# Expert up-projection reordered: the two up matrices run one after the other, with loads, semaphores and the Silu start rearranged to match

A Trainium2 kernel in raw Bass, reviewed for correctness before it was run.

## The reference

~~~python
import math
import jax, jax.numpy as jnp
from jax import lax
import numpy as np
D_MODEL = 1024
BATCH = 1
SEQ = 512
DEPTH = 1
HEAD_DIM = 64
SB_HEADS = 8
SB_WIDTH = SB_HEADS * HEAD_DIM
RW_HEADS = 8
RW_WIDTH = RW_HEADS * HEAD_DIM
DECAY_LORA = 64
ICLR_LORA = 64
GATE_LORA = 160
N_BRANCHES = 2
SHIFT_WIDTH = 3 * RW_WIDTH + DECAY_LORA + ICLR_LORA + GATE_LORA
IN_COLS = 3 * SB_WIDTH + SHIFT_WIDTH + N_BRANCHES * D_MODEL
N_GROUPS = 4
EXPERTS_PER_GROUP = 8
N_EXPERTS = N_GROUPS * EXPERTS_PER_GROUP
TOP_K_IN_GROUP = 2
D_EXPERT = 512
Q_BLOCK = 128
NORM_EPS = 1e-6
GN_EPS = 64e-5
L2_EPS = 1e-12
kernel_name = 'hybrid_stickbreak_rwkv7_hmoe_block'
def rmsnorm(x, g):
    xf = x.astype(jnp.float32)
    inv = lax.rsqrt(jnp.mean(xf * xf, axis=-1, keepdims=True) + NORM_EPS)
    return (xf * inv).astype(x.dtype) * g
def stick_breaking_attention(q, k, v):
    seq_len = q.shape[2]
    scale = 1.0 / math.sqrt(q.shape[-1])
    outs = []
    for i in range(seq_len // Q_BLOCK):
        q0 = i * Q_BLOCK
        n_keys = q0 + Q_BLOCK
        qb = q[:, :, q0:n_keys].astype(jnp.float32)
        kb = k[:, :, :n_keys].astype(jnp.float32)
        vb = v[:, :, :n_keys].astype(jnp.float32)
        z = jnp.einsum('bhqd,bhkd->bhqk', qb, kb) * scale
        t_idx = q0 + jnp.arange(Q_BLOCK)[:, None]
        s_idx = jnp.arange(n_keys)[None, :]
        strict = s_idx < t_idx
        log_keep = jnp.where(strict, jax.nn.log_sigmoid(-z), 0.0)
        later = lax.cumsum(log_keep, axis=3, reverse=True) - log_keep
        att = jnp.where(strict, jnp.exp(jax.nn.log_sigmoid(z) + later), 0.0)
        outs.append(jnp.einsum('bhqk,bhkd->bhqd', att, vb).astype(v.dtype))
    return jnp.concatenate(outs, axis=2)
def token_shift(p, mu):
    prev = jnp.pad(p[:, :-1], ((0, 0), (1, 0), (0, 0)))
    return p + mu * (prev - p)
def rwkv7_time_mix(cols, shift_mu, w0, w_decay_up, a0, w_iclr_up, w_gate_up, k_k, k_a, r_k, lnx_w, lnx_b):
    b, s, _ = cols.shape
    xs = token_shift(cols, shift_mu)
    r, k, v, wd, ad, gd = jnp.split(
        xs, [RW_WIDTH, 2 * RW_WIDTH, 3 * RW_WIDTH, 3 * RW_WIDTH + DECAY_LORA,
             3 * RW_WIDTH + DECAY_LORA + ICLR_LORA], axis=-1)
    w = -jax.nn.softplus(-(w0 + jnp.tanh(wd) @ w_decay_up)) - 0.5
    decay = jnp.exp(-jnp.exp(w.astype(jnp.float32)))
    a = jax.nn.sigmoid(a0 + ad @ w_iclr_up)
    g = jax.nn.sigmoid(gd) @ w_gate_up
    kk = k * k_k
    k = k * (1.0 + (a - 1.0) * k_a)
    def heads(t):
        return t.astype(jnp.float32).reshape(b, s, RW_HEADS, HEAD_DIM)
    r_h, k_h, v_h, a_h, kk_h, dec_h = heads(r), heads(k), heads(v), heads(a), heads(kk), heads(decay)
    kk_h = kk_h / jnp.maximum(jnp.sqrt(jnp.sum(kk_h * kk_h, axis=-1, keepdims=True)), L2_EPS)
    vec_a = -kk_h
    vec_b = kk_h * a_h
    def step(state, inp):
        r_t, dec_t, k_t, v_t, a_t, b_t = inp
        sa = jnp.einsum('bhvk,bhk->bhv', state, a_t)
        state = (state * dec_t[:, :, None, :] + sa[..., None] * b_t[:, :, None, :]
                 + v_t[..., None] * k_t[:, :, None, :])
        return state, jnp.einsum('bhvk,bhk->bhv', state, r_t)
    tm = lambda t: jnp.moveaxis(t, 1, 0)
    state0 = jnp.zeros((b, RW_HEADS, HEAD_DIM, HEAD_DIM), jnp.float32)
    _, y = lax.scan(step, state0, (tm(r_h), tm(dec_h), tm(k_h), tm(v_h), tm(vec_a), tm(vec_b)))
    y = jnp.moveaxis(y, 0, 1)
    mean = jnp.mean(y, axis=-1, keepdims=True)
    var = jnp.mean(jnp.square(y - mean), axis=-1, keepdims=True)
    yn = ((y - mean) * lax.rsqrt(var + GN_EPS)).reshape(b, s, RW_WIDTH)
    yn = yn * lnx_w.astype(jnp.float32) + lnx_b.astype(jnp.float32)
    bonus = jnp.sum(r_h * k_h * r_k.astype(jnp.float32), axis=-1, keepdims=True) * v_h
    out = (yn + bonus.reshape(b, s, RW_WIDTH)) * g.astype(jnp.float32)
    return out.astype(cols.dtype)
def hybrid_mixer(h, w_in, gate_bias, shift_mu, w0, w_decay_up, a0, w_iclr_up, w_gate_up,
                 k_k, k_a, r_k, lnx_w, lnx_b, w_o_sb, w_o_rw, w_out):
    b, s, _ = h.shape
    p = h @ w_in
    q, k, v, rw_cols, gate_logits = jnp.split(
        p, [SB_WIDTH, 2 * SB_WIDTH, 3 * SB_WIDTH, 3 * SB_WIDTH + SHIFT_WIDTH], axis=-1)
    to_bhsd = lambda t: t.reshape(b, s, SB_HEADS, HEAD_DIM).transpose(0, 2, 1, 3)
    y_sb = stick_breaking_attention(to_bhsd(q), to_bhsd(k), to_bhsd(v))
    y_sb = y_sb.transpose(0, 2, 1, 3).reshape(b, s, SB_WIDTH)
    y_rw = rwkv7_time_mix(rw_cols, shift_mu, w0, w_decay_up, a0, w_iclr_up, w_gate_up,
                          k_k, k_a, r_k, lnx_w, lnx_b)
    gates = jax.nn.sigmoid(gate_logits + gate_bias)
    g_sb, g_rw = jnp.split(gates, 2, axis=-1)
    merged = g_sb * (y_sb @ w_o_sb) + g_rw * (y_rw @ w_o_rw)
    return merged @ w_out
def hierarchical_moe(h, w_group, w_router, w_up1, w_up3, w_down):
    b, s, d = h.shape
    t = h.reshape(b * s, d)
    n = t.shape[0]
    group_logits = (t @ w_group).astype(jnp.float32)
    group_prob = jax.nn.softmax(group_logits, axis=-1)
    group_sel = jnp.argmax(group_logits, axis=-1)
    group_w = jnp.max(group_prob, axis=-1, keepdims=True)
    expert_logits = (t @ w_router).astype(jnp.float32).reshape(n, N_GROUPS, EXPERTS_PER_GROUP)
    in_group = jnp.einsum('nge,ng->ne', expert_logits, jax.nn.one_hot(group_sel, N_GROUPS, dtype=jnp.float32))
    top_p, top_i = lax.top_k(jax.nn.softmax(in_group, axis=-1), TOP_K_IN_GROUP)
    top_p = top_p / jnp.sum(top_p, axis=-1, keepdims=True)
    expert_ids = group_sel[:, None] * EXPERTS_PER_GROUP + top_i
    combine = jnp.sum(jax.nn.one_hot(expert_ids, N_EXPERTS, dtype=jnp.float32)
                      * (group_w * top_p)[..., None], axis=1).astype(t.dtype)
    y = jnp.zeros_like(t)
    for e in range(N_EXPERTS):
        hid = jax.nn.silu(t @ w_up1[e]) * (t @ w_up3[e])
        y = y + combine[:, e:e + 1] * (hid @ w_down[e])
    return y.reshape(b, s, d)
def setup_inputs(seed: int = 0) -> dict:
    key = jax.random.key(seed)
    ks = jax.random.split(key, 32)
    f32 = jnp.float32
    L = DEPTH
    def nrm(k, shape, scale):
        return jax.random.normal(k, shape, f32) * scale
    return {
        'x': nrm(ks[0], (BATCH, SEQ, D_MODEL), 1.0),
        'c': nrm(ks[1], (BATCH, D_MODEL), 1.0),
        'w_mod': nrm(ks[2], (L, D_MODEL, 6 * D_MODEL), 0.5 * D_MODEL ** -0.5),
        'b_mod': nrm(ks[3], (L, 6 * D_MODEL), 0.01),
        'norm_gains': 1.0 + nrm(ks[4], (L, 4, D_MODEL), 0.02),
        'w_in': nrm(ks[5], (L, D_MODEL, IN_COLS), D_MODEL ** -0.5),
        'gate_bias': nrm(ks[6], (L, N_BRANCHES * D_MODEL), 0.01),
        'shift_mu': jax.random.uniform(ks[7], (L, SHIFT_WIDTH), f32),
        'w0': nrm(ks[8], (L, RW_WIDTH), 0.5),
        'w_decay_up': nrm(ks[9], (L, DECAY_LORA, RW_WIDTH), 0.5 * DECAY_LORA ** -0.5),
        'a0': nrm(ks[10], (L, RW_WIDTH), 0.1),
        'w_iclr_up': nrm(ks[11], (L, ICLR_LORA, RW_WIDTH), ICLR_LORA ** -0.5),
        'w_gate_up': nrm(ks[12], (L, GATE_LORA, RW_WIDTH), GATE_LORA ** -0.5),
        'k_k': 0.85 + nrm(ks[13], (L, RW_WIDTH), 0.05),
        'k_a': 1.0 + nrm(ks[14], (L, RW_WIDTH), 0.05),
        'r_k': nrm(ks[15], (L, RW_HEADS, HEAD_DIM), 0.1),
        'lnx_w': 1.0 + nrm(ks[16], (L, RW_WIDTH), 0.02),
        'lnx_b': nrm(ks[17], (L, RW_WIDTH), 0.01),
        'w_o_sb': nrm(ks[18], (L, SB_WIDTH, D_MODEL), SB_WIDTH ** -0.5),
        'w_o_rw': nrm(ks[19], (L, RW_WIDTH, D_MODEL), RW_WIDTH ** -0.5),
        'w_out': nrm(ks[20], (L, D_MODEL, D_MODEL), D_MODEL ** -0.5),
        'w_group': nrm(ks[21], (L, D_MODEL, N_GROUPS), D_MODEL ** -0.5),
        'w_router': nrm(ks[22], (L, D_MODEL, N_EXPERTS), D_MODEL ** -0.5),
        'w_up1': nrm(ks[23], (L, N_EXPERTS, D_MODEL, D_EXPERT), D_MODEL ** -0.5),
        'w_up3': nrm(ks[24], (L, N_EXPERTS, D_MODEL, D_EXPERT), D_MODEL ** -0.5),
        'w_down': nrm(ks[25], (L, N_EXPERTS, D_EXPERT, D_MODEL), D_EXPERT ** -0.5),
    }
def reference(x, c, w_mod, b_mod, norm_gains, w_in, gate_bias, shift_mu, w0, w_decay_up, a0,
              w_iclr_up, w_gate_up, k_k, k_a, r_k, lnx_w, lnx_b, w_o_sb, w_o_rw, w_out,
              w_group, w_router, w_up1, w_up3, w_down):
    for l in range(DEPTH):
        mod = jax.nn.silu(c) @ w_mod[l] + b_mod[l]
        sh1, sc1, gt1, sh2, sc2, gt2 = [m[:, None, :] for m in jnp.split(mod, 6, axis=-1)]
        h = rmsnorm(x, norm_gains[l, 0]) * (1.0 + sc1) + sh1
        y = hybrid_mixer(h, w_in[l], gate_bias[l], shift_mu[l], w0[l], w_decay_up[l], a0[l],
                         w_iclr_up[l], w_gate_up[l], k_k[l], k_a[l], r_k[l], lnx_w[l], lnx_b[l],
                         w_o_sb[l], w_o_rw[l], w_out[l])
        x = x + gt1 * rmsnorm(y, norm_gains[l, 1])
        h = rmsnorm(x, norm_gains[l, 2]) * (1.0 + sc2) + sh2
        y = hierarchical_moe(h, w_group[l], w_router[l], w_up1[l], w_up3[l], w_down[l])
        x = x + gt2 * rmsnorm(y, norm_gains[l, 3])
    return x
_drawn_inputs = setup_inputs
def setup_inputs(seed=0):
    import zlib
    import numpy as np
    out = dict(_drawn_inputs(seed))
    spreads = {}
    factors = {'gate_bias': 7.372, 'k_k': 4.407, 'lnx_w': 3.122, 'lnx_b': 8.0}
    for name, (base, spread) in spreads.items():
        noise = np.random.default_rng([zlib.crc32(name.encode()), seed]).standard_normal(out[name].shape)
        drawn = base * np.exp(spread * noise) if base else spread * noise
        out[name] = __import__('jax').numpy.asarray(drawn.astype(out[name].dtype))
    for name, factor in factors.items():
        out[name] = (out[name] * factor).astype(out[name].dtype)
    return out
~~~

## The kernel before

This version passed the check below.

Parts that the change does not touch are left out, as marked.

~~~python
from contextlib import ExitStack
import numpy as np
import concourse.bass as bass
from concourse import mybir
F32 = mybir.dt.float32
F32R = mybir.dt.float32r
I32 = mybir.dt.int32
ALU = mybir.AluOpType
ACT = mybir.ActivationFunctionType
AX = mybir.AxisListType.X
P = 128
T = 512
D = 1024
KD = D // P
NT = T // P
W = 512
FT = W // P
HD = 64
NH = 8
C = 64
NCH = T // C
E = 32
EG = 8
NG = 4
CAP = 64
NSET = 3
LOOPED = 30
MAXO = 18
LAST = LOOPED + MAXO
MAXB = LAST + E - LOOPED
NOWHERE = 4096
DECAY = float(np.exp(-0.5))
BIG = 1e30
COL_Q, COL_K, COL_V = 0, W, 2 * W
COL_RW = 3 * W
COL_LORA = COL_RW + 3 * W
N_LORA = 288
COL_GATE = COL_LORA + N_LORA
OFF = [0, 512, 1024, 896]
WID = [T - P * j for j in range(NT)]
ZW = 1280
# ... lines 42 to 44 left out
CONST = {}
# ... lines 46 to 49 left out
NCONST = _at
NEARLY = CONST["ntri"][0]
_rows = [("mu", 15), ("w0", 4), ("a0", 4), ("kk", 4), ("ka", 4), ("rk", 4), ("lnw", 4), ("lnb", 4), ("gb", 16),
         ("bl", 32), ("gl", 24)]
NROW = sum(w for _, w in _rows)
_pw = _rows + [("c", 8), ("bmod", 16), ("g0", 8), ("silc", 8), ("omka", 4), ("A1", 8), ("SH1", 8), ("ss", 16), ("rs", 16),
               ("modc", 32)]
PAR = {}
# ... lines 58 to 61 left out
NPAR = _at
# ... lines 63 to 91 left out
def build(nc, x, c, w_mod, b_mod, gains, w_in, gate_bias, shift_mu, w0, w_decay_up, a0, w_iclr_up, w_gate_up,
# ... lines 93 to 95 left out
    with ctx:
        def sb(name, shape, dt=F32):
            return ctx.enter_context(nc.sbuf_tensor(name, shape, dt))
        def sem(name):
            return ctx.enter_context(nc.semaphore(name))
        h2_dram = nc.dram_tensor("h2_rows", [T, D], F32, kind="Internal").ap()
        mod_dram = nc.dram_tensor("late_rows", [4, D], F32, kind="Internal").ap()
# ... lines 103 to 105 left out
        with (nc.sbuf_tensor("results", [P, D], F32R) as yo, nc.sbuf_tensor("key_rows", [P, 2, T], F32) as key_rows,
              nc.sbuf_tensor("key_diagonals", [P, 2, NT, P], F32) as key_diag):
            pass
        h_lo_first = sb("h_lower_first", [P, 6, T], F32R)
        with (nc.sbuf_tensor("w_upper", [P, 3, KD, P], F32R) as w_hi, nc.sbuf_tensor("h_lower_last", [P, 2, T], F32R) as h_lo_last,
              nc.sbuf_tensor("w_lower1", [P, 4096], F32R) as w_lo1, nc.sbuf_tensor("w_lower2", [P, 4096], F32R) as w_lo2,
              nc.sbuf_tensor("between0", [P, 6 * 2048], F32), nc.sbuf_tensor("wo1_lower", [P, KD, T], F32R) as wo1_lower,
              nc.sbuf_tensor("between1", [P, 7 * 2048], F32), nc.sbuf_tensor("h_upper", [P, KD, T], F32R) as h_hi):
            pass
        with nc.sbuf_tensor("m_lower", [P, KD, T], F32R) as m_lower:
            pass
        with (nc.sbuf_tensor("over0", [P, 4096], F32), nc.sbuf_tensor("wo0_lower", [P, KD, 512], F32R) as wo0_lower,
              nc.sbuf_tensor("over1", [P, 4096 + 1024], F32), nc.sbuf_tensor("m_upper0", [P, 2, 512], F32R) as m_upper0,
              nc.sbuf_tensor("beside_rows", [P, 2048], F32), nc.sbuf_tensor("m_upper2", [P, 4, 512], F32R) as m_upper2,
              nc.sbuf_tensor("over2", [P, 6 * 2048], F32), nc.sbuf_tensor("wo0_upper0", [P, 4, 512], F32R) as wo0_upper0,
              nc.sbuf_tensor("over3", [P, 2048], F32), nc.sbuf_tensor("wo0_upper1", [P, 4, 512], F32R) as wo0_upper1,
              nc.sbuf_tensor("over4", [P, 2048], F32), nc.sbuf_tensor("m_upper1", [P, 2, 512], F32R) as m_upper1,
              nc.sbuf_tensor("over5", [P, 3072], F32), nc.sbuf_tensor("wo1_upper", [P, KD, 512], F32R) as wo1_upper):
            pass
        with (nc.sbuf_tensor("on0", [P, 3 * 4096 + 2048], F32), nc.sbuf_tensor("orw_upper0", [P, 2, D], F32R) as orw_upper0,
              nc.sbuf_tensor("on1", [P, 6 * 2048], F32), nc.sbuf_tensor("orw_upper1", [P, 2, D], F32R) as orw_upper1,
              nc.sbuf_tensor("on2", [P, 2048], F32), nc.sbuf_tensor("y_lower", [P, FT, T], F32R) as y_lo,
              nc.sbuf_tensor("on3", [P, 3 * 2048], F32), nc.sbuf_tensor("orw_lower1", [P, 2, D], F32R) as orw_lower1):
            pass
        ring = sb("ring", [P, 3, 4096])
        with nc.sbuf_tensor("under_gates", [P, 2 * 2048], F32), nc.sbuf_tensor("gate_upper", [P, 2, KD, P], F32R) as gate_hi:
            pass
        with nc.sbuf_tensor("below", [P, 10 * 2048], F32), nc.sbuf_tensor("sp_parts", [P, 4, ZW], F32R) as sp_parts:
            pass
        with nc.sbuf_tensor("under_back", [P, 12 * 2048 + 512], F32), nc.sbuf_tensor("back", [P, NSET, T], F32R) as back:
# ... lines 136 to 140 left out
        with nc.sbuf_tensor("h_lower_kept", [P, 2, T], F32R) as h_kept:
            pass
        raw = sb("raw", [P, 2, T + 1])
        PC = sb("PC", [P, FT * NCH])
        ST = sb("ST", [P, 2, FT * HD])
        SDZ = sb("SDZ", [P, 2, FT * HD])
# ... lines 147 to 153 left out
        ps = ctx.enter_context(nc.psum_tensor("ps", [P, 8, 512], F32))
# ... lines 155 to 178 left out
        AR = S(s_AR, 2).rearrange("p (f c a t) -> p f c a t", f=FT, c=NCH, a=2)
        lora = S(s_lora, 1).rearrange("p (a t) -> p a t", a=4)
        tok = {i: arena[:, i, :].rearrange("p (c f d) -> p c f d", c=NCH, f=FT) for i in (s_Vt, s_Bt, s_Kt, s_H)}
        chk = {i: arena[:, i, :].rearrange("p (f c t) -> p f c t", f=FT, c=NCH)
               for i in (s_MT, s_X, s_XT, s_Mak, s_Mrb, s_Mrk, s_W, s_B, s_Kd)}
        eb = S(s_scr, 3)
        e_buf, l_buf = ([eb[:, ZW * i:ZW * i + ZW] for i in (j, j + 1)] for j in (0, 2))
        sp_lo, sp_hi = ([sp_parts[:, i, :] for i in (j, j + 1)] for j in (0, 2))
        z_of = [psf[:, 1536 * i:1536 * i + ZW] for i in range(2)]
        merged = ring[:, 0, :].rearrange("p (k t) -> p k t", k=KD)
        rows = S(s_rows, 2).rearrange("p (m n) -> p m n", m=4)
        x1 = S(s_x1, 2).rearrange("p (t n) -> p t n", t=NT)
# ... lines 191 to 210 left out
        erow = raw[0:3 * KD, 1, 1:P + 1]
        gates_rw = ring[:, 2, :].rearrange("p (k t) -> p k t", k=KD)
        gated = S(5, 1)[:, 0:1024].rearrange("p (b n) -> p b n", b=2)
        eset_up = [(ring[:, 0, :], ring[:, 1, :]), (S(8, 2), S(10, 2)), (S(0, 2), S(15, 2))]
        eset_down = [(ring[:, 2, 0:2048], ring[:, 2, 2048:4096]), (S(6, 1), S(7, 1)), (S(2, 1), S(5, 1))]
        hrow = [S(14, 1)[0:CAP, 0:D], S(14, 1)[0:CAP, D:2 * D], S(13, 1)[0:CAP, D:2 * D]]
        hgT = S(12, 1)[:, 0:512].rearrange("p (k s) -> p k s", k=KD)
        sil, hid, hidT = (S(13, 1)[:, 256 * i:256 * i + 256] for i in range(3))
        acc = x1
        x1_rows = [S(i)[:, 0:D] for i in (0, 1, 15, 16)]
        route2 = ST[:, :, :].rearrange("p b n -> p (b n)")
        key, w_slot, w_now, std2 = route2[:, 0:2 * NT], route2[:, 8:8 + MAXB], route2[:, 64:64 + NSET], route2[:, 72:72 + NT]
        slot_key = route2[:, 80:80 + NSET]
        selw = SAs[:, :, :].rearrange("p b n -> p (b n)")[:, 0:2 * NT * MAXB].rearrange("p (c t b) -> p c t b", c=2, t=NT)
        def two_banks(a):
            return a.rearrange("p (h n) -> p h n", h=2)
        def whole(t):
            return ps[:, FIN_BANK[t]:FIN_BANK[t] + 2, :]
        def up_pair(u, k):
            if u == 0:
                return ring[:, 0:2, 512 * k:512 * k + 512]
            q, o = k // 4, 512 * (k % 4)
            first, step = ((8, 2), (0, 15))[u - 1]
            return arena[:, first + q:first + q + step + 1:step, o:o + 512]
        row_out = raw[:, :, :].rearrange("p a n -> p (a n)")[:, 0:D]
        rsc = S(12, 1)
        selb = S(13, 1)[:, 0:2 * NT * MAXB].rearrange("p (c t b) -> p c t b", c=2, t=NT)
        ovb = S(13, 1)[:, 400:400 + MAXO * E].rearrange("p (m e) -> p m e", e=E)
        def rview(a, n, t):
            return rsc[:, a:a + n].rearrange("p (t n) -> p t n", t=t)
        fin_sq = S(2)[:, 0:D]
        silp_ready, mod_done, wr_in = sem("silp_ready"), sem("mod_done"), sem("wr_in")
        prow_zero, rows_in, rows_turned = sem("prow_zero"), sem("rows_in"), sem("rows_turned")
        consts_in, params_in, lora_in, x_in = sem("consts_in"), sem("params_in"), sem("lora_in"), sem("x_in")
        ring_in = [sem(f"place{i}_in") for i in range(7)]
        dve_chunk = sem("dve_chunk")
# ... lines 247 to 255 left out
        N_RW = len(proj_tiles)
        proj_tiles += [(name, P * f, P) for name in ("AQ", "AK") for f in range(FT)]
        N_UNITS = len(proj_tiles) + KD // 2
# ... lines 259 to 285 left out
        logit_done, gsum_ready, oh_ready, rank_done, factor_ready, table_done, route_ready = (sem(n) for n in (
            "logit_done", "gsum_ready", "oh_ready", "rank_done", "factor_ready", "table_done", "route_ready"))
        w_in_sem = [[sem(f"expert_w{m}_in{u}") for m in range(3)] for u in range(NSET)]
        up_half = sem("up_half")
        zeroed, idx_link = sem("zeroed"), sem("idx_link")
# ... lines 291 to 296 left out
        UP_BANK, DOWN_BANK = 2, 3
        BACK_BANK, FIN_BANK = (4, 6, 4, 6), (4, 6, 0, 2)
        SUMMED_BY_PE = (0, 3)
# ... lines 300 to 302 left out
        N_SMALL = 1
        FILL_ATT = 2
        X_BANK = (0, 1, 2, 3, 4, 3, 5, 6)
        LATE_BANK = (2, 3, 4, 5, 2, 3, 2, 3)
        GRAM_FILL = (1, 2)
        GR_PART = 6
        GN_BANK = (0, 1, 6, 7, 4, 5, 6, 7)
        HP_BANK = (0, 1, 6, 7)
# ... lines 311 to 317 left out
        EARLY = (0, 2, 1, 3)
# ... lines 319 to 339 left out
        GATE_HALVES = 2 * KD
        W_ROUNDED, W_SPLIT, H_SPLIT, H_ROUNDED = N_UNITS + GATE_HALVES, N_UNITS + GATE_HALVES + FT, KD // 2 + 1 + FT, KD + 2 + FT
# ... lines 342 to 345 left out
        def used_by(n):
# ... lines 347 to 350 left out
            return {"LORA": (pa_done, 3), "CK": (pa_done, 7), "CR": (pa_done, 11), "CV": (pa_done, 15), "AQ": (pa_done, 31),
                    "AK": (pa_done, 35), "AV": (pa_done, 39), "GS0": (mix_done, 2), "GS1": (mix_done, 4),
                    "GS2": (mix_done, 6), "GS3": (mix_done, 8), "OSB": (mix_done, 16), "GR0": (mix_done, 18),
                    "GR1": (mix_done, 20), "GR2": (mix_done, 22), "GR3": (mix_done, 24)}[name]
        def arrived(eng, name):
            n = chunk_names.index(name)
            eng.wait_ge(ring_in[slot_of[n]], 16 * slot_of[:n + 1].count(slot_of[n]))
        def ring_place(n):
            if slot_of[n] >= 5:
                return S({5: 6, 6: 11}[slot_of[n]], 2)
            at = {3: 4096, 4: 4096 + 2048}.get(slot_of[n], 4096 * slot_of[n])
            return ring[:, :, :].rearrange("p s n -> p (s n)")[:, at:at + chunk_table[n][2]]
        def chunk(name, k):
            return ring_place(chunk_names.index(name)).rearrange("p (k n) -> p k n", k=k)
        def unit(n):
            if n >= len(proj_tiles):
                k = 2 * (n - len(proj_tiles))
                return "AV", slice(k, k + 2), slice(0, W)
            name, a, w = proj_tiles[n]
            return name, slice(0, KD), slice(a, a + w)
        def upper(n):
            if n >= len(proj_tiles):
# ... lines 373 to 378 left out
            return place.rearrange("p (k n) -> p k n", k=KD)[:, ks, cols]
        def gate_half(i):
            n, q = i // 2, 4 * (i % 2)
            ks, cols = slice(q, q + 4), slice(P * (n % 2), P * (n % 2) + P)
            low = w_lo1[:, 2048 * (n // 2 % 2):2048 * (n // 2 % 2) + 2048].rearrange("p (k n) -> p k n", k=KD)
            return gate_hi[:, n % 2, ks, :], low[:, ks, cols], chunk(f"GR{n // 2}", KD)[:, ks, cols]
        up1 = w_up1.rearrange("o e (p k) n -> p (o e) (k n)", k=KD)
        up3 = w_up3.rearrange("o e (p k) n -> p (o e) (k n)", k=KD)
        dn = w_down.rearrange("o e (h p j) n -> p (o e) h (j n)", p=P, j=2)
        esrc = [up1, up3, dn]
        def load_expert(eng, u, m, e):
            if m < 2:
                for i in range(2):
                    src = esrc[i][:, bass.ds(e, 1), 2048 * m:2048 * m + 2048].rearrange("p a n -> p (a n)")
                    eng.dma_start(eset_up[u][i][:, 2048 * m:2048 * m + 2048], src).then_inc(w_in_sem[u][m], 16)
            elif u < 2:
                src = dn[:, bass.ds(e, 1), :, :].rearrange("p a k n -> p (a k) n")
                dst = [ring[:, 2, :], S(6, 2)][u].rearrange("p (h n) -> p h n", h=2)
                eng.dma_start(dst, src).then_inc(w_in_sem[u][m], 16)
            else:
                src = dn[:, bass.ds(e, 1), :, :].rearrange("p a k n -> p (a k) n")
                for i in range(2):
                    eng.dma_start(eset_down[u][i], src[:, i, :]).then_inc(w_in_sem[u][m], 16)
        def down_in(u):
            return 16 if u < 2 else 32
        def load_orw(eng):
            eng.wait_ge(hp_done, 4)
            wsrc = w_o_rw.rearrange("o (k p) n -> p (o k) n", p=P)
            for i in range(2):
                eng.dma_start(orw[i], wsrc[:, 2 * i:2 * i + 2, :]).then_inc(orw_in, 16)
        block = ctx.enter_context(nc.Block())
        @block.sync
        def _(sp):
            sp.wait_ge(params_in, 16 * N_SMALL)
            for n, (name, src, width, sl) in enumerate(chunk_table):
                if name == "GR2":
                    load_orw(sp)
                if before[n] is not None:
                    s, v = used_by(before[n])
                    sp.wait_ge(s, v)
                if name == "CR":
# ... lines 420 to 430 left out
                if name == "WO0":
                    sp.wait_ge(sb_gated, KD)
                    sp.wait_ge(rows_moved, 16)
                    for m in range(4):
                        if m in (0, 3):
                            sp.dma_start(rows[:, 0, :] if m == 0 else row_out, mod_dram[m, :].partition_broadcast(P)).then_inc(rows_moved, 16)
                        else:
                            sp.dma_start(V(("SH1", "A1")[m - 1]), mod_dram[m, :].rearrange("(p k) -> p k", k=KD)).then_inc(rows_moved, 16)
                sp.dma_start(ring_place(n).rearrange("p (k n) -> p k n", k=src.shape[1]), src).then_inc(ring_in[sl], 16)
            sp.wait_ge(merged_ready, KD)
            load_expert(sp, 0, 2, 0)
            sp.wait_ge(mix_done, 4 * KD)
            load_expert(sp, 1, 0, 1)
            sp.wait_ge(y_done, NT)
            load_expert(sp, 1, 2, 1)
            sp.wait_ge(y_done, 2 * NT)
            load_expert(sp, 0, 0, 0)
            load_expert(sp, 0, 1, 0)
            load_expert(sp, 1, 1, 1)
            first = lambda i, m: esrc[i][:, bass.ds(2, 1), 2048 * m:2048 * m + 2048].rearrange("p a n -> p (a n)")
            first_down = dn[:, bass.ds(2, 1), :, :].rearrange("p a k n -> p (a k) n")
            sp.wait_ge(x1_ready, 2 * NT)
            for m in range(2):
                sp.dma_start(eset_up[2][0][:, 2048 * m:2048 * m + 2048], first(0, m)).then_inc(w_in_sem[2][m], 16)
            sp.dma_start(eset_down[2][0], first_down[:, 0, :]).then_inc(w_in_sem[2][2], 16)
            sp.wait_ge(logit_done, NT)
            sp.wait_ge(h2_moved, 16 * NT)
            sp.wait_ge(rows_moved, 16 * 5 + 2)
            for m in range(2):
                sp.dma_start(eset_up[2][1][:, 2048 * m:2048 * m + 2048], first(1, m)).then_inc(w_in_sem[2][m], 16)
            sp.dma_start(eset_down[2][1], first_down[:, 1, :]).then_inc(w_in_sem[2][2], 16)
            with sp.Fori(0, LOOPED // NSET - 1) as it:
                for u in range(NSET):
                    sp.wait_ge(up_half, NSET * it + (u + 1))
                    load_expert(sp, u, 0, NSET * it + (NSET + u))
                    sp.wait_ge(up_done, NSET * it + (u + 1))
                    load_expert(sp, u, 1, NSET * it + (NSET + u))
                    sp.wait_ge(down_done, NSET * it + (u + 1))
                    load_expert(sp, u, 2, NSET * it + (NSET + u))
            sp.wait_ge(route_ready, 1)
            n_over = sp.value_load(nblk_i[0:1, 1:2], min_val=0, max_val=MAXO // NSET)
            with sp.If(n_over > 0):
                with sp.Fori(0, n_over) as it:
                    for u in range(NSET):
                        e = sp.value_load(nblk_i[0:1, bass.ds(NSET * it + 2 + u, 1)], min_val=0, max_val=E - 1)
                        sp.wait_ge(up_half, NSET * it + (LOOPED + u + 1 - NSET))
                        load_expert(sp, u, 0, e)
                        sp.wait_ge(up_done, NSET * it + (LOOPED + u + 1 - NSET))
                        load_expert(sp, u, 1, e)
                        sp.wait_ge(down_done, NSET * it + (LOOPED + u + 1 - NSET))
                        load_expert(sp, u, 2, e)
            with sp.Else():
                sp.nop()
            sp.nop()
            again = sp.value_load(nblk_i[0:1, 20:21], min_val=LOOPED // NSET - 1, max_val=(LOOPED + MAXO) // NSET - 1)
            for u in range(E - LOOPED):
                sp.wait_ge(up_half, NSET * again + (u + 1))
                sp.sem_inc(register_pass, 1)
                load_expert(sp, u, 0, LOOPED + u)
                sp.wait_ge(up_done, NSET * again + (u + 1))
                sp.sem_inc(register_pass, 1)
                load_expert(sp, u, 1, LOOPED + u)
                sp.wait_ge(down_done, NSET * again + (u + 1))
                sp.sem_inc(register_pass, 1)
                load_expert(sp, u, 2, LOOPED + u)
            sp.wait_ge(up_done, NSET * again + NSET)
            sp.sem_inc(register_pass, 1)
            for t in range(NT):
# ... lines 499 to 507 left out
        def _(pool):
# ... lines 509 to 577 left out
            with pool.Fori(0, again) as it:
                for u in range(NSET):
                    pool.wait_ge(hg_done, NSET * it + (u + 1))
                    nc.gpsimd.tensor_copy(idx_now[:, u:u + 1], idx_i[:, bass.ds(NSET * it + (NSET + u), 1)]).then_inc(idx_link, 1)
                    pool.wait_ge(idx_link, NSET * it + (u + 1))
                    pool.sem_inc(register_pass, 1)
                    gather_rows(u, idx_now[:, u:u + 1])
                    pool.wait_ge(yo_ready, NSET * it + (u + 1))
                    nc.gpsimd.tensor_copy(w_now[:, u:u + 1], w_slot[:, bass.ds(NSET * it + (NSET + u), 1)]).then_inc(w_now_ready, 1)
            for u in range(E - LOOPED):
                pool.wait_ge(hg_done, NSET * again + (u + 1))
# ... lines 589 to 598 left out
        def _(act):
# ... lines 600 to 604 left out
            A = nc.scalar.activation
# ... lines 606 to 615 left out
            for name, src in (("w0", w0), ("a0", a0), ("kk", k_k), ("ka", k_a), ("lnw", lnx_w), ("lnb", lnx_b),
                              ("gb", gate_bias)):
                a, w = PAR[name]
                act.dma_start(prow[a:a + w, :], src.rearrange("o (f p) -> (o f) p", p=P)).then_inc(rows_in, 16)
            a, w = PAR["bl"]
            act.dma_start(prow[a:a + w, :], b_mod[0:1, 2 * D:].rearrange("o (f p) -> (o f) p", p=P)).then_inc(rows_in, 16)
# ... lines 622 to 694 left out
            for n in range(0, 3 * NCH, 2):
# ... lines 696 to 698 left out
                A(dst[0:64, cc, :, :], src[:, :, 0:64], ACT.Copy)
                A(dst[64:128, cc, :, :], src[:, :, 64:128], ACT.Copy).then_inc(tr_act, 1)
            act.wait_ge(lora_in, 16 * 5)
            A(tri_r[:, 0, :], K("ntri"), ACT.Copy)
# ... lines 703 to 874 left out
                link(A(h2tok[:, t % 2, :], x1[:, t, :], ACT.Copy, scale=V("rs", 8 + t)))
                act.dma_start(h2_dram[P * t:P * t + P, :], h2tok[:, t % 2, :]).then_inc(h2_moved, 16)
            act.wait_ge(oh_ready, 2)
            A(rt[:, 16:32], rt[:, 0:16], ACT.Exp)
            A(rt[:, 36:40], rt[:, 32:36], ACT.Exp).then_inc(gsum_ready, 1)
            act.wait_ge(zeroed, 1)
            act.wait_ge(table_done, 1)
            A(hrow[0][:, 0:512], ps[0:CAP, 0, :], ACT.Copy).then_inc(rows_moved, 1)
            act.wait_ge(route_ready, 1)
            nc.scalar.preload_act_table_set("silu_and_others")
            again = act.value_load(nblk_i[0:1, 20:21], min_val=LOOPED // NSET - 1, max_val=(LOOPED + MAXO) // NSET - 1)
            def expert_act(blocks, weight, loaded=None, final=False):
                act.wait_ge(up_done, blocks)
                A(sil, ps[:, UP_BANK, 0:256], ACT.Silu).then_inc(sil_ready, 1)
                if final:
                    nc.scalar.preload_act_table_set("natural_log_exp_and_others")
                if loaded is not None:
                    act.wait_ge(w_now_ready, loaded)
                act.wait_ge(down_done, blocks)
                for a, h in ((0, 0), (HD, 512)):
                    last = A(yo[a:a + HD, h:h + 512], ps[a:a + HD, DOWN_BANK, :], ACT.Copy, scale=weight[a:a + HD, :])
                    if final or a:
                        last.then_inc(yo_upper, 1)
            for u in range(NSET):
                expert_act(u + 1, w_now[:, u:u + 1], NSET)
# ... lines 900 to 915 left out
        def _(dve):
# ... lines 917 to 921 left out
            TT, TS, STT, CP = (nc.vector.tensor_tensor, nc.vector.tensor_scalar, nc.vector.scalar_tensor_tensor,
# ... lines 923 to 934 left out
            def late_steps(j, ks):
                acc, src = acc_l[j], chunk(f"MOD{4 + j}", KD)
                if ks[0] == 0:
                    arrived(dve, f"MOD{4 + j}")
# ... lines 939 to 962 left out
            def modulation_columns(half):
# ... lines 964 to 966 left out
                link(TT(V("A1", at, 4), ps[:, 7, 8 + at:12 + at], V("bmod", 8 + at, 4), ALU.add))
                STT(V("A1", at, 4), V("A1", at, 4), 1.0, V("g0", at, 4), ALU.add, ALU.mult).then_inc(modcol_ready, 1)
            def odd_rows(half):
                dve.wait_ge(modcol_ready, half + 1)
# ... lines 971 to 1051 left out
            for n in range(1, 3 * NCH, 2):
# ... lines 1053 to 1055 left out
                CP(dst[0:64, cc, :, :], src[:, :, 0:64])
                CP(dst[64:128, cc, :, :], src[:, :, 64:128]).then_inc(tr_dve, 1)
            dve.wait_ge(tr_done, 3 * NCH)
            for p in range(NH // 2):
# ... lines 1060 to 1093 left out
            for f in range(FT):
                BA = psf[:, 0:1024].rearrange("p (c a t) -> p c a t", c=NCH, a=2)
                KA = psf[:, 3072:4096].rearrange("p (c a t) -> p c a t", c=NCH, a=2)
                MM = ps[:, 4 + f % 2, :].rearrange("p (c t) -> p c t", c=NCH)
# ... lines 1098 to 1186 left out
            R = rview
# ... lines 1188 to 1320 left out
            def add_back(t, sent):
                dve.wait_ge(back_done, sent)
                TT(two_banks(acc[:, t, :]), two_banks(acc[:, t, :]), ps[:, BACK_BANK[t]:BACK_BANK[t] + 2, :], ALU.add).then_inc(back_added, 1)
            def yo_lower(blocks, weight, final=False):
                dve.wait_ge(yo_upper, blocks)
                for a, h in ((0, 0), (HD, 512)):
                    o = HD - a
                    if final and a:
                        last.then_inc(yo_ready, 1)
                        dve.wait_ge(yo_upper, blocks + 1)
                    last = STT(yo[o:o + HD, h:h + 512], ps[a:a + HD, DOWN_BANK, :], weight[a:a + HD, :],
                               yo[a:a + HD, h:h + 512].bitcast(F32), ALU.mult, ALU.subtract)
                last.then_inc(yo_ready, 1)
            turn_steps = 2 * NSET + 1
            def back_rows(u, turn):
# ... lines 1336 to 1338 left out
                TS(b, key_rows[:, 0, :], slot, None, ALU.is_equal).then_inc(back_step, 1)
                dve.wait_ge(back_step, turn_steps * turn + (2 * u + 2))
                STT(b, key_rows[:, 1, :], slot, b.bitcast(F32), ALU.is_equal, ALU.add).then_inc(back_step, 1)
                if u == NSET - 1:
                    dve.wait_ge(back_step, turn_steps * turn + turn_steps)
                    TS(slot_key, slot_key, float(NSET * CAP), None, ALU.add).then_inc(back_step, 1)
            def expert_dve(before, rows, weight, first=False, last=False):
                if not first:
                    add_back(0, NT * before - 3)
                    add_back(1, NT * before - 2)
                rows()
                dve.wait_ge(sil_ready, before + 1)
                TT(hid, sil, ps[:, UP_BANK, 256:512], ALU.mult).then_inc(hid_ready, 1)
                dve.wait_ge(ht_done, before + 1)
                CP(hidT, ps[:, 1, 0:256]).then_inc(ht_ready, 1)
                if first:
                    dve.wait_ge(table_done, 4)
                    CP(w_slot, ps[:, BACK_BANK[0], 0:MAXB]).then_inc(table_ready, 1)
                    dve.wait_ge(table_ready, 2)
                if not last:
                    rows_turned_in(before + 2)
                if not first:
                    add_back(2, NT * before - 1)
                    add_back(3, NT * before)
                yo_lower(before + 1, weight, last)
            nc.vector.reciprocal(std2, V("rs", 8, NT))
            ohw = selw.rearrange("p c t b -> p (c t) b")
            for i in range(N2):
                TS(ohw[:, i, :], K("iota64")[:, 0:MAXB], blk_[:, i:i + 1], routf[:, i:i + 1], ALU.is_equal, ALU.mult).then_inc(factor_ready, 1)
            dve.wait_ge(table_done, 3)
            CP(key_rows[:, :, :], ps[:, BACK_BANK[1]:BACK_BANK[1] + 2, :]).then_inc(back_added, 1)
            dve.wait_ge(back_added, 1)
            dve.wait_ge(zeroed, 2)
            for u in range(NSET):
                expert_dve(u, lambda: back_rows(u, 0), w_now[:, u:u + 1], first=(u == 0))
            with dve.Fori(0, again) as it:
                for u in range(NSET):
                    expert_dve(NSET * it + (NSET + u), lambda: back_rows(u, it + 1), w_now[:, u:u + 1])
            def back_rows_last(u):
                b, slot = back[:, u, :], K("slot")[:, NSET + u:NSET + u + 1]
                link(TS(b, key_rows[:, 0, :], slot, None, ALU.is_equal))
                STT(b, key_rows[:, 1, :], slot, b.bitcast(F32), ALU.is_equal, ALU.add)
            for u in range(E - LOOPED):
                expert_dve(NSET * again + (NSET + u), lambda: back_rows_last(u), w_slot[:, LAST + u:LAST + u + 1],
                           last=(u == E - LOOPED - 1))
            row2 = row_out.rearrange("p (h n) -> p h n", h=2)
# ... lines 1385 to 1407 left out
        def _(pe):
# ... lines 1409 to 1631 left out
            for f in range(FT):
                def products(src, o):
                    for cc in range(NCH):
                        for a in (0, HD):
# ... lines 1636 to 1724 left out
            for cc in range(NCH):
                cur = ST[:, cc % 2, :]
                def gate_part(at):
                    n, k = divmod(GR_PART * cc + at, KD)
                    gate("GR", n, (k, k + 1), 2 + n % 2)
# ... lines 1730 to 1823 left out
            for t in range(NT):
                for k in range(KD):
                    if k == 2 and t >= 2:
                        router_logits(t - 2)
                    if k == 4 and t >= 1:
                        transposes_x1(t - 1)
                    last = output_products(1, t, k)
# ... lines 1831 to 1840 left out
            def ranks(t0):
                pe.wait_ge(oh_ready, t0 // 2 + 1)
                mm(ps[:, 4, E * t0:E * (t0 + 2)], K("before"), oh[:, t0:t0 + 2, :], start=(t0 == 0), stop=False, skip_group_check=True)
                for q in (t0, t0 + 1):
                    last = mm(ps[:, 4, E * (q + 1):E * (NT + 1)].rearrange("p (t e) -> p t e", e=E), K("ones"),
# ... lines 1846 to 1856 left out
            for ch in range(2):
                ohr = rview(1168 + 256 * ch, 256, 4)
                for t in range(NT):
                    pe.wait_ge(factor_ready, 1 + NT * ch + t + 1)
                    for hf in range(2):
                        last = mm(ps[64 * hf:64 * hf + 64, 3, 0:MAXB], ohr[:, t, :], selb[:, ch, t, :], start=(ch == 0 and t == 0),
                                  stop=(ch == 1 and t == NT - 1))
            last.then_inc(table_done, 1)
            def turn_rows(u, count):
                pe.wait_ge(hrow_in[u], count * 16)
                pe.sem_inc(register_pass, 1)
                turned(u)
            def turned(u):
                hv = hrow[u].rearrange("p (q k) -> p k q", k=KD)
                for k in range(KD):
                    last = tr(ps[:, 0, CAP * k:CAP * k + CAP], hv[:, k, :], ident[0:CAP, 0:CAP])
                last.then_inc(hg_done, 1)
            def send_back(u, t, bank):
                for h in range(2):
                    ins = mm(ps[:, bank + h, :], back[:, u, P * t:P * t + P], yo[:, 512 * h:512 * h + 512], start=True, stop=True)
                return ins
            def expert_up(u, it, before):
                pe.wait_ge(hg_ready, NSET * it + (u + 1))
                pe.wait_ge(w_in_sem[u][0], it * 32 + 32)
                for k in range(KD):
                    if k == KD // 2:
                        last.then_inc(up_half, 1)
                        if before is not None:
                            pe.wait_ge(yo_ready, before)
                            pe.wait_ge(back_added, NT * before - 3)
                            for t in range(2):
                                send_back((u - 1) % NSET, t, BACK_BANK[t]).then_inc(back_done, 1)
                        pe.wait_ge(w_in_sem[u][1], it * 32 + 32)
                    for hf in range(2):
                        last = mm(ps[64 * hf:64 * hf + 64, UP_BANK, :].rearrange("p (m n) -> p m n", m=2), hgT[:, k, :],
                                  up_pair(u, k)[:, :, 256 * hf:256 * hf + 256], start=(k == 0), stop=(k == KD - 1))
                last.then_inc(up_done, 1)
            def expert_down(u, it, before):
                pe.wait_ge(hid_ready, NSET * it + (u + 1))
                for j in range(2):
                    last = tr(ps[:, 1, P * j:P * j + P], hid.rearrange("p (n j) -> p j n", j=2)[:, j, :], ident)
                last.then_inc(ht_done, 1)
                if before is not None:
                    pe.wait_ge(back_added, NT * before - 1)
                    for t in (2, 3):
                        send_back((u - 1) % NSET, t, BACK_BANK[t]).then_inc(back_done, 1)
                pe.wait_ge(ht_ready, NSET * it + (u + 1))
                pe.wait_ge(w_in_sem[u][2], it * down_in(u) + down_in(u))
                hv2 = hidT.rearrange("p (j h s) -> p j h s", j=2, h=2)
                for k in range(4):
                    wd = eset_down[u][k // 2].rearrange("p (k n) -> p k n", k=2)
                    for hf in range(2):
                        last = mm(ps[64 * hf:64 * hf + 64, DOWN_BANK, :], hv2[:, k % 2, k // 2, :],
                                  wd[:, k % 2, 512 * hf:512 * hf + 512], start=(k == 0), stop=(k == 3))
                last.then_inc(down_done, 1)
            def slot_weights():
                for c in range(2):
                    ohr = rview(1168 + 256 * c, 256, 4)
                    for t in range(NT):
                        pe.wait_ge(factor_ready, 2 * NT + 3 + NT * c + t + 1)
                        for hf in range(2):
                            last = mm(ps[64 * hf:64 * hf + 64, BACK_BANK[0], 0:MAXB], ohr[:, t, :], selw[:, c, t, :],
                                      start=(c == 0 and t == 0), stop=(c == 1 and t == NT - 1))
                last.then_inc(table_done, 1)
            pe.wait_ge(rows_moved, 16 * 5 + 2)
            turned(0)
            for c in range(2):
                pe.wait_ge(factor_ready, 2 * NT + 1 + c + 1)
                last = mm(ps[:, BACK_BANK[1] + c, :], K("ones"), key_diag[:, c].rearrange("p t q -> p (t q)"), start=True, stop=True)
            last.then_inc(table_done, 1)
            def expert(u, turn, before, last=False):
                expert_up(u, turn, before)
                if before is None:
                    slot_weights()
                if not last:
                    turn_rows((u + 1) % NSET, turn + 1)
                expert_down(u, turn, before)
            for u in range(NSET):
                expert(u, 0, u if u else None)
# ... lines 1936 to 1945 left out
            def last_block(t, h):
                return mm(ps[:, FIN_BANK[t] + h, :], back[:, 1, P * t:P * t + P], yo[:, 512 * h:512 * h + 512],
                          start=t not in SUMMED_BY_PE, stop=True)
            pe.wait_ge(back_added, NT * NSET * again + (NT * (NSET + 1) + 1))
            pe.sem_inc(register_pass, 1)
            carried_sums(0)
            pe.wait_ge(yo_ready, NSET * again + (NSET + 2))
            pe.sem_inc(register_pass, 1)
            for t in range(3):
                last_block(t, 0)
            pe.wait_ge(yo_ready, NSET * again + (NSET + 3))
            pe.sem_inc(register_pass, 1)
            for t in range(3):
# ... lines 1959 to 1962 left out
_INS = ['x', 'c', 'w_mod', 'b_mod', 'norm_gains', 'w_in', 'gate_bias', 'shift_mu', 'w0', 'w_decay_up', 'a0',
        'w_iclr_up', 'w_gate_up', 'k_k', 'k_a', 'r_k', 'lnx_w', 'lnx_b', 'w_o_sb', 'w_o_rw', 'w_out',
        'w_group', 'w_router', 'w_up1', 'w_up3', 'w_down']
def kernel(**inputs):
# ... lines 1967 to 1970 left out
    for name in _INS:
        a = np.ascontiguousarray(inputs[name])
        arrays[f"in_{name}"] = a
        args.append(nc.dram_tensor(f"in_{name}", a.shape, mybir.dt.from_np(a.dtype), kind="ExternalInput").ap())
    arrays["in_consts"] = constants()
    args.append(nc.dram_tensor("in_consts", (P, NCONST), F32, kind="ExternalInput").ap())
    args.append(nc.dram_tensor("out_0", (1, T, D), F32, kind="ExternalOutput").ap())
# ... lines 1978 to 1981 left out
~~~

## The change

Each expert's up-projection used to walk the contraction once, with both up matrices side by side in every matmul. It now finishes the whole product with `w_up1` before starting the one with `w_up3`, so ScalarE can begin Silu at `up_half` while TensorE is still computing the second factor. Up weights arrive one whole matrix per DMA instead of as two half matrices, except in set 1's first load, which still comes in halves, and an up matrix's buffer is refilled as soon as its own product is finished. VectorE gains a wait on `up_done` before it multiplies the two factors.

~~~diff
--- before.py
+++ after.py
@@ -225,14 +225,8 @@
         def two_banks(a):
             return a.rearrange("p (h n) -> p h n", h=2)
         def whole(t):
             return ps[:, FIN_BANK[t]:FIN_BANK[t] + 2, :]
-        def up_pair(u, k):
-            if u == 0:
-                return ring[:, 0:2, 512 * k:512 * k + 512]
-            q, o = k // 4, 512 * (k % 4)
-            first, step = ((8, 2), (0, 15))[u - 1]
-            return arena[:, first + q:first + q + step + 1:step, o:o + 512]
         row_out = raw[:, :, :].rearrange("p a n -> p (a n)")[:, 0:D]
         rsc = S(12, 1)
         selb = S(13, 1)[:, 0:2 * NT * MAXB].rearrange("p (c t b) -> p c t b", c=2, t=NT)
         ovb = S(13, 1)[:, 400:400 + MAXO * E].rearrange("p (m e) -> p m e", e=E)
@@ -387,19 +381,23 @@
         dn = w_down.rearrange("o e (h p j) n -> p (o e) h (j n)", p=P, j=2)
         esrc = [up1, up3, dn]
         def load_expert(eng, u, m, e):
             if m < 2:
-                for i in range(2):
-                    src = esrc[i][:, bass.ds(e, 1), 2048 * m:2048 * m + 2048].rearrange("p a n -> p (a n)")
-                    eng.dma_start(eset_up[u][i][:, 2048 * m:2048 * m + 2048], src).then_inc(w_in_sem[u][m], 16)
+                src = esrc[m][:, bass.ds(e, 1), :].rearrange("p a n -> p (a n)")
+                eng.dma_start(eset_up[u][m], src).then_inc(w_in_sem[u][m], 16)
             elif u < 2:
                 src = dn[:, bass.ds(e, 1), :, :].rearrange("p a k n -> p (a k) n")
                 dst = [ring[:, 2, :], S(6, 2)][u].rearrange("p (h n) -> p h n", h=2)
                 eng.dma_start(dst, src).then_inc(w_in_sem[u][m], 16)
             else:
                 src = dn[:, bass.ds(e, 1), :, :].rearrange("p a k n -> p (a k) n")
                 for i in range(2):
                     eng.dma_start(eset_down[u][i], src[:, i, :]).then_inc(w_in_sem[u][m], 16)
+        def load_up_part(eng, u, m, part, e):
+            at = slice(2048 * part, 2048 * part + 2048)
+            src = esrc[m][:, bass.ds(e, 1), at].rearrange("p a n -> p (a n)")
+            eng.dma_start(eset_up[u][m][:, at], src).then_inc(w_in_sem[u][m], 16)
+        UP_FIRST = ((16, 16), (32, 32), (16, 16))
         def down_in(u):
             return 16 if u < 2 else 32
         def load_orw(eng):
             eng.wait_ge(hp_done, 4)
@@ -439,26 +437,25 @@
                 sp.dma_start(ring_place(n).rearrange("p (k n) -> p k n", k=src.shape[1]), src).then_inc(ring_in[sl], 16)
             sp.wait_ge(merged_ready, KD)
             load_expert(sp, 0, 2, 0)
             sp.wait_ge(mix_done, 4 * KD)
-            load_expert(sp, 1, 0, 1)
+            load_up_part(sp, 1, 0, 0, 1)
+            load_up_part(sp, 1, 1, 0, 1)
             sp.wait_ge(y_done, NT)
             load_expert(sp, 1, 2, 1)
             sp.wait_ge(y_done, 2 * NT)
             load_expert(sp, 0, 0, 0)
             load_expert(sp, 0, 1, 0)
-            load_expert(sp, 1, 1, 1)
-            first = lambda i, m: esrc[i][:, bass.ds(2, 1), 2048 * m:2048 * m + 2048].rearrange("p a n -> p (a n)")
+            load_up_part(sp, 1, 0, 1, 1)
+            load_up_part(sp, 1, 1, 1, 1)
             first_down = dn[:, bass.ds(2, 1), :, :].rearrange("p a k n -> p (a k) n")
             sp.wait_ge(x1_ready, 2 * NT)
-            for m in range(2):
-                sp.dma_start(eset_up[2][0][:, 2048 * m:2048 * m + 2048], first(0, m)).then_inc(w_in_sem[2][m], 16)
+            load_expert(sp, 2, 0, 2)
             sp.dma_start(eset_down[2][0], first_down[:, 0, :]).then_inc(w_in_sem[2][2], 16)
             sp.wait_ge(logit_done, NT)
             sp.wait_ge(h2_moved, 16 * NT)
             sp.wait_ge(rows_moved, 16 * 5 + 2)
-            for m in range(2):
-                sp.dma_start(eset_up[2][1][:, 2048 * m:2048 * m + 2048], first(1, m)).then_inc(w_in_sem[2][m], 16)
+            load_expert(sp, 2, 1, 2)
             sp.dma_start(eset_down[2][1], first_down[:, 1, :]).then_inc(w_in_sem[2][2], 16)
             with sp.Fori(0, LOOPED // NSET - 1) as it:
                 for u in range(NSET):
                     sp.wait_ge(up_half, NSET * it + (u + 1))
@@ -883,9 +880,9 @@
             act.wait_ge(route_ready, 1)
             nc.scalar.preload_act_table_set("silu_and_others")
             again = act.value_load(nblk_i[0:1, 20:21], min_val=LOOPED // NSET - 1, max_val=(LOOPED + MAXO) // NSET - 1)
             def expert_act(blocks, weight, loaded=None, final=False):
-                act.wait_ge(up_done, blocks)
+                act.wait_ge(up_half, blocks)
                 A(sil, ps[:, UP_BANK, 0:256], ACT.Silu).then_inc(sil_ready, 1)
                 if final:
                     nc.scalar.preload_act_table_set("natural_log_exp_and_others")
                 if loaded is not None:
@@ -1347,8 +1344,9 @@
                     add_back(0, NT * before - 3)
                     add_back(1, NT * before - 2)
                 rows()
                 dve.wait_ge(sil_ready, before + 1)
+                dve.wait_ge(up_done, before + 1)
                 TT(hid, sil, ps[:, UP_BANK, 256:512], ALU.mult).then_inc(hid_ready, 1)
                 dve.wait_ge(ht_done, before + 1)
                 CP(hidT, ps[:, 1, 0:256]).then_inc(ht_ready, 1)
                 if first:
@@ -1876,22 +1874,21 @@
                     ins = mm(ps[:, bank + h, :], back[:, u, P * t:P * t + P], yo[:, 512 * h:512 * h + 512], start=True, stop=True)
                 return ins
             def expert_up(u, it, before):
                 pe.wait_ge(hg_ready, NSET * it + (u + 1))
-                pe.wait_ge(w_in_sem[u][0], it * 32 + 32)
-                for k in range(KD):
-                    if k == KD // 2:
-                        last.then_inc(up_half, 1)
-                        if before is not None:
-                            pe.wait_ge(yo_ready, before)
-                            pe.wait_ge(back_added, NT * before - 3)
-                            for t in range(2):
-                                send_back((u - 1) % NSET, t, BACK_BANK[t]).then_inc(back_done, 1)
-                        pe.wait_ge(w_in_sem[u][1], it * 32 + 32)
-                    for hf in range(2):
-                        last = mm(ps[64 * hf:64 * hf + 64, UP_BANK, :].rearrange("p (m n) -> p m n", m=2), hgT[:, k, :],
-                                  up_pair(u, k)[:, :, 256 * hf:256 * hf + 256], start=(k == 0), stop=(k == KD - 1))
-                last.then_inc(up_done, 1)
+                for m in range(2):
+                    if m == 1 and before is not None:
+                        pe.wait_ge(yo_ready, before)
+                        pe.wait_ge(back_added, NT * before - 3)
+                        for t in range(2):
+                            send_back((u - 1) % NSET, t, BACK_BANK[t]).then_inc(back_done, 1)
+                    pe.wait_ge(w_in_sem[u][m], it * 16 + UP_FIRST[u][m])
+                    for k in range(KD):
+                        for hf in range(2):
+                            at = 512 * k + 256 * hf
+                            last = mm(ps[64 * hf:64 * hf + 64, UP_BANK, 256 * m:256 * m + 256], hgT[:, k, :],
+                                      eset_up[u][m][:, at:at + 256], start=(k == 0), stop=(k == KD - 1))
+                    last.then_inc((up_half, up_done)[m], 1)
             def expert_down(u, it, before):
                 pe.wait_ge(hid_ready, NSET * it + (u + 1))
                 for j in range(2):
                     last = tr(ps[:, 1, P * j:P * j + P], hid.rearrange("p (n j) -> p j n", j=2)[:, j, :], ident)
~~~

## The check

The check is the build for the chip, then a run in the instruction-level simulator with its race detector on. The run must end, and the outputs must be finite and agree with the reference within bounds. The ways it can end:

A. it passes
B. a data race: two accesses to the same memory (SBUF, PSUM or DRAM) that nothing orders, a PSUM bank conflict among them
C. a semaphore race: a wait that different increments can meet, or an increment or clear that is not ordered with a wait and can change what the wait sees
D. deadlock or hang: instructions wait on each other for ever, whether the build finds the cycle, the simulator stops, or the run times out
E. NaN or inf turns up in an output or on the way
F. wrong values: finite, but they differ from the reference by more than the check allows
G. a read of memory that was never written or still holds another tile's data, or an access out of bounds
H. the build refuses the kernel: no space, an operand or instruction that the hardware rules do not allow, or a check of the builder such as low-precision accumulation
I. the chip stops the program with an error

## The review, before the run

**Weight semaphores.**
- Set 0 gets one DMA per matrix, so 16 and 16.
- Set 1 gets two `load_up_part` DMAs per matrix, so 32 and 32.
- Set 2 gets one `load_expert` per matrix, so 16 and 16.
- `UP_FIRST = ((16, 16), (32, 32), (16, 16))` matches. Every later turn adds 16, and PE waits for `it * 16 + UP_FIRST[u][m]`.
- A later DMA on the same semaphore is issued only after `up_half` or `up_done`, hence after PE passed the earlier wait. No early satisfaction is possible.

**Weight buffers.** `up_half` now fires on the last `w_up1` matmul, and SP then overwrites only `eset_up[u][0]`. `up_done` guards `eset_up[u][1]` in the same way. The prologue fills the same arena slots behind the same waits as before: S(8) and S(10) after `mix_done`, S(9) and S(11) after `y_done`, S(0,2) after `x1_ready`, S(15,2) after `rows_moved`. Safe.

**Indices.** `512 * k + 256 * hf` inside `eset_up[u][m]` names the same elements as the removed `up_pair`. Output columns `256 * m` keep up1 at 0:256 and up3 at 256:512, which is what Silu and the product read. Safe.

**Accumulation bits.** At m=1, k=0, `start` clears the written-bits of the whole bank in the quadrants it touches. The m=0 group has already had its `stop`, and clearing bits leaves the data in place. `turned` already packs eight transposes into one bank this way. The interleaved `hf` groups lie in different quadrants. Values should be right.

**`sil`, `hid`, `hidT`.** Silu of the next expert follows `up_half`. PE reaches that only after the previous `expert_down`, which waited on `hid_ready`, so the old `sil` has been consumed. The yo writes still wait on `down_done`. The waits PE makes between the two products (`yo_ready`, `back_added`) are not needed by Silu.

**VectorE.** It now waits on both `sil_ready` and `up_done` before reading 256:512. The next expert's write to `UP_BANK` comes after `hid_ready`. Safe.

**Deadlock.** PE's `back_added` wait before m=1 depends on the previous expert's adds. Silu depends only on the first product. There is no cycle.

**PSUM bank `UP_BANK` = 2, the least trusted place.** One bank holds 512 fp32 columns, so both products share it. ACT now runs `act.wait_ge(up_half, blocks)` and then reads `ps[:, UP_BANK, 0:256]` on all 128 partitions.

After signalling `up_half`, PE goes on to write `ps[64 * hf:64 * hf + 64, UP_BANK, 256:512]` on the same partitions. Before m=1 PE waits only on `yo_ready`, `back_added` and `w_in_sem[u][1]`. None of these says that this expert's Silu has finished reading. `sil_ready` is waited on by VectorE alone, and PE meets its effect only through `hid_ready`, after `up_done`.

The columns are disjoint, but bank and quadrants are the same. The Trainium skill's "PSUM — Partial Sum Buffer" page says that a TensorE write and a ScalarE read there collide whatever the columns, and that the chip does not arbitrate.

The first expert has `before is None`, so not even `send_back` work stands between the products. Sixteen matmuls follow `up_half` directly once the second matrix is in, and Silu takes a few hundred nanoseconds beside them. The overlap is what the change aims for, so it will occur.

The old code had Silu wait for `up_done`, so no PE write to the bank was left when ACT read. The final `yo_lower` also overlaps two engines in one bank, but in different partition halves, which is allowed. Banks 0, 1, 3 and 4–7 are taken by other expert stages, so up3 was not moved to a bank of its own.

What remains open is whether the detector tracks PSUM by bank or by bytes. By bytes alone this would pass.

Chances: A 20%, B 71%, C 2%, D 2%, E 1%, F 1%, G 1%, H 1%, I 1%.

Forecast: B.

## The result

The version failed with a data race.

~~~text
PsumBankConflict: PSUM bank conflict (core 0): Activation READ(ps) and the earlier PE WRITE(ps) both use PSUM bank 2, partitions 0-31, and nothing orders them: the earlier instruction is PE instruction #3384 and engine Activation is only synchronized with PE instructions through #3375. Two engines may not access one 2048-byte PSUM bank within the same 32-partition quadrant at the same time, reads included and whether or not their bytes overlap (here partitions 0-63 on PE and 0-127 on Activation): the bank is one single-ported RAM per partition and the hardware does not arbitrate. On trn2 the NEFF runs to completion and NRT reports TRAINIUM_NC_ERROR_TYPE_PSUM_COLLISION (NRT_EXEC_COMPLETED_WITH_ERR, code 1004), a colliding read can return corrupted data and a colliding Activation or DVE write is mostly dropped; measured for every pairing of a PE write, an Activation read or write and a DVE read or write in one block, clean across quadrants and across banks. Order the two with a semaphore wait, or put them on different banks. (neuron-cc's scheduler fences such pairs, in a pass concourse does not run; Tile serializes the accesses to each PSUM bank.)
Prior Instruction I-6814 :  PE Matmult out=[dt.float32@ps_set+1280:[[4096, 64], [1, 256]]] in=[dt.float32@ring_set+6144:[[12288, 128], [1, 256]], dt.float32@arena_set+24832:[[34816, 128], [1, 64]]] start_tensor_calc=False stop_tensor_calc=False tile_size=(128, 64) tile_position=(0, 0) 
Current Instruction I-1475 : ACT Activation wait:S[up_half]>=1 out=[dt.float32@arena_set+26624:[[34816, 128], [1, 256]]] in=[dt.float32@ps_set+1024:[[4096, 128], [1, 256]], 0, 1, 0] func=ActivationFunctionType.Silu  update:S[sil_ready]++1
~~~

## The repair

A later version passed the same check. Against the failing version:

~~~diff
--- before.py
+++ after.py
@@ -875,19 +875,19 @@
             A(rt[:, 16:32], rt[:, 0:16], ACT.Exp)
             A(rt[:, 36:40], rt[:, 32:36], ACT.Exp).then_inc(gsum_ready, 1)
             act.wait_ge(zeroed, 1)
             act.wait_ge(table_done, 1)
             A(hrow[0][:, 0:512], ps[0:CAP, 0, :], ACT.Copy).then_inc(rows_moved, 1)
             act.wait_ge(route_ready, 1)
             nc.scalar.preload_act_table_set("silu_and_others")
             again = act.value_load(nblk_i[0:1, 20:21], min_val=LOOPED // NSET - 1, max_val=(LOOPED + MAXO) // NSET - 1)
             def expert_act(blocks, weight, loaded=None, final=False):
-                act.wait_ge(up_half, blocks)
+                act.wait_ge(up_done, blocks)
                 A(sil, ps[:, UP_BANK, 0:256], ACT.Silu).then_inc(sil_ready, 1)
                 if final:
                     nc.scalar.preload_act_table_set("natural_log_exp_and_others")
                 if loaded is not None:
                     act.wait_ge(w_now_ready, loaded)
                 act.wait_ge(down_done, blocks)
                 for a, h in ((0, 0), (HD, 512)):
                     last = A(yo[a:a + HD, h:h + 512], ps[a:a + HD, DOWN_BANK, :], ACT.Copy, scale=weight[a:a + HD, :])
                     if final or a:
@@ -1339,19 +1339,18 @@
                 if u == NSET - 1:
                     dve.wait_ge(back_step, turn_steps * turn + turn_steps)
                     TS(slot_key, slot_key, float(NSET * CAP), None, ALU.add).then_inc(back_step, 1)
             def expert_dve(before, rows, weight, first=False, last=False):
                 if not first:
                     add_back(0, NT * before - 3)
                     add_back(1, NT * before - 2)
                 rows()
                 dve.wait_ge(sil_ready, before + 1)
-                dve.wait_ge(up_done, before + 1)
                 TT(hid, sil, ps[:, UP_BANK, 256:512], ALU.mult).then_inc(hid_ready, 1)
                 dve.wait_ge(ht_done, before + 1)
                 CP(hidT, ps[:, 1, 0:256]).then_inc(ht_ready, 1)
                 if first:
                     dve.wait_ge(table_done, 4)
                     CP(w_slot, ps[:, BACK_BANK[0], 0:MAXB]).then_inc(table_ready, 1)
                     dve.wait_ge(table_ready, 2)
                 if not last:
                     rows_turned_in(before + 2)
~~~

## Which parts matter

Each of these was run through the same check:

- only the part of the repair at lines 884 to 884 (from `act.wait_ge(up_half, blocks)`) of the failing version: passed the check
- only the part of the repair at lines 1348 to 1348 (from `dve.wait_ge(up_done, before + 1)`) of the failing version: failed with a data race, as before

## Why

**The fault.** The change splits the up-projection into two passes over one PSUM bank. It lets ScalarE read the first result while TensorE writes the second.

TensorE writes both products to `ps[64 * hf:64 * hf + 64, UP_BANK, 256 * m:256 * m + 256]` with `UP_BANK` equal to 2. The line `last.then_inc((up_half, up_done)[m], 1)` raises `up_half` on the last matmul of m=0. ScalarE then runs:

- `act.wait_ge(up_half, blocks)`
- `A(sil, ps[:, UP_BANK, 0:256], ACT.Silu)`

Sixteen matmuls of m=1 still have to be written to columns 256:512 of that bank. No wait on the TensorE side holds them until Silu has read. Before m=1 TensorE waits for `yo_ready` and `back_added` (only when `before` is set) and for the second weight matrix. TensorE first depends on this expert's Silu through `hid_ready`, which comes after `up_done`.

**The numbers in the message.**
- `wait:S[up_half]>=1` is the first expert, where `before` is `None` and no `send_back` stands between the passes.
- The TensorE output starts at `ps_set+1280`, which is 2 · 512 + 256: bank 2, column 256, so m=1. The read starts at `ps_set+1024`, column 0 of the same bank.
- The weight operand starts at `ring_set+6144`, which is 4096 + 2048, so `at` is 2048, k=4 and hf=0. The other operand, `arena_set+24832`, is 12 · 2048 + 64 · 4, which is `hgT[:, k, :]` at k=4.
- In m=1 that matmul is number 2 · 4 + 0 + 1 = 9. The tool says that Activation is synchronized through #3375 and that the writer is #3384, a difference of nine. So #3375 fits the matmul that raised `up_half`.

TensorE covers partitions 0-63 and ScalarE 0-127, so they share partitions 0-63; the message names the first quadrant, 0-31. The columns are disjoint, but the rule goes by bank and quadrant.

**The repair.** The line that cures it is `act.wait_ge(up_done, blocks)`. The run with this part alone passed. `up_done` rides on the last m=1 matmul, so no write of that expert to bank 2 is left when Silu reads. The next expert's writes are ordered too. `expert_down` waits for `hid_ready`, VectorE gives it after `sil_ready`, and ScalarE gives `sil_ready` on the Silu itself. This is real ordering; it does not merely silence the check. Its price is that Silu no longer overlaps the second product.

The other part removes `dve.wait_ge(up_done, before + 1)`. It has no share in the cure: that part alone failed with a data race as before. Once Silu waits for `up_done`, the removed wait follows from `sil_ready`.

The new weight loads, `UP_FIRST` and the order of the matmuls are unchanged in the passing version, so none of them by itself made the check fail. The cure leaves SP's use of `up_half`, to refill `eset_up[u][0]`, as it was.

**What is not settled.** The message does not say why it names the ninth matmul rather than the first of m=1. Putting the second product in a bank of its own would also separate the engines and keep the overlap. It is not run, and the visible expert code already uses the other seven banks.

## On a chip

Yes, where the two accesses overlap in time: the Trainium skill's page "PSUM — Partial Sum Buffer" reports, as measured on trn2, that a TensorE write and a ScalarE read in one bank and quadrant raise `PSUM_COLLISION` even at disjoint columns, and that the colliding read mostly returns wrong data. The tool message agrees on the collision, says that a colliding read can return corrupted data, and gives code 1004. The code's order lets this kernel's Silu and second product overlap on a chip; whether they would was not run.

## The review in hindsight

The forecast was right, and so was the place it trusted least. The step that decided it was asking what lies between `up_half` and the end of the bank's use. The review listed TensorE's waits before m=1 and found that "None of these says that this expert's Silu has finished reading". It then judged the pair by bank and quadrant rather than by columns. It also singled out the first expert, the one in the message, because `before is None` leaves no `send_back` work between the passes.

One small flaw is the argument from timing: "The overlap is what the change aims for, so it will occur". The tool's complaint is that "nothing orders them", so the missing wait was enough and the duration of Silu was not needed. The doubt about tracking by bytes, the one the review left open, is answered by the message: "whether or not their bytes overlap".

Its findings of no fault in the weight counts, the written-bits and the `UP_FIRST` waits agree with the repaired version, which keeps that code and passes.

## What to carry to other kernels

When a wait is moved to an earlier semaphore so that a reader can start sooner, list every write the producer still makes to that PSUM bank after the new signal. Disjoint columns do not separate two engines; check whether a wait orders the two accesses, or whether they lie in different banks or different 32-partition quadrants. A result that is complete in its own columns may still not be read while another engine writes the same bank and quadrant. To overlap reading one product with computing the next, consider separate banks for the two products, and check what else uses the second bank at that time.
